# A change to a kernel

A Trainium2 kernel in Tile for eight cores. Each change is traced through the code before it is run; then its result is given, and at the end why.

## The inputs

From the reference program:

~~~python
D_MODEL = 1024
BATCH = 1
SEQ = 512
DEPTH = 1
MIX_WIDTH = D_MODEL
CONV_WIDTH = MIX_WIDTH // 2
CONV_GROUPS = 8
CONV_K = 3
MLSTM_HEADS = 4
MLSTM_V_DIM = (MIX_WIDTH - CONV_WIDTH) // MLSTM_HEADS
MLSTM_QK_DIM = MLSTM_V_DIM // 2
CHUNK = 128
D_FF = 2816
FFN_RESIDUAL_SCALE = 0.5
EPS = 1e-6
NEG_INF = -1e30
IN_SIZES = (CONV_WIDTH, CONV_WIDTH, CONV_WIDTH,
            MLSTM_HEADS * MLSTM_QK_DIM, MLSTM_HEADS * MLSTM_QK_DIM,
            MLSTM_HEADS * MLSTM_V_DIM, MLSTM_HEADS * MLSTM_V_DIM,
            2 * MLSTM_HEADS, 2 * MLSTM_HEADS)
W_IN_COLS = sum(IN_SIZES)
kernel_name = "hybrid_conv_mlstm_macaron_sandwich_encoder"
_drawn_inputs = setup_float32
def setup_float32(seed: int = 0) -> dict:
    key = jax.random.key(0)
    ks = jax.random.split(key, 20)
    H = MLSTM_HEADS
    def nrm(k, shape, scale):
        return jax.random.normal(k, shape, jnp.float32) * scale
    def gain(k, n):
        return 1.0 + 0.05 * jax.random.normal(k, (DEPTH, n), jnp.float32)
    f_bias = jnp.tile(jnp.linspace(3.0, 6.0, H, dtype=jnp.float32), 2)[None, :] + nrm(ks[12], (DEPTH, 2 * H), 0.1)
    return {
        'x': jax.random.normal(ks[0], (BATCH, SEQ, D_MODEL), jnp.float32),
        'norm_ffn1_pre': gain(ks[1], D_MODEL),
        'norm_ffn1_post': gain(ks[2], D_MODEL),
        'w_ffn1_in': nrm(ks[3], (DEPTH, D_MODEL, 2 * D_FF), D_MODEL ** -0.5),
        'w_ffn1_out': nrm(ks[4], (DEPTH, D_FF, D_MODEL), D_FF ** -0.5),
        'norm_mix_pre': gain(ks[5], D_MODEL),
        'norm_mix_post': gain(ks[6], D_MODEL),
        'w_mix_in': nrm(ks[7], (DEPTH, D_MODEL, W_IN_COLS), D_MODEL ** -0.5),
        'conv_w': nrm(ks[8], (DEPTH, CONV_K, CONV_WIDTH), CONV_K ** -0.5),
        'conv_b': nrm(ks[9], (DEPTH, CONV_WIDTH), 0.02),
        'gate_i_bias': nrm(ks[10], (DEPTH, 2 * H), 0.1),
        'gate_f_bias': f_bias,
        'mlstm_norm': gain(ks[11], H * MLSTM_V_DIM),
        'w_mix_out': nrm(ks[13], (DEPTH, MIX_WIDTH, D_MODEL), MIX_WIDTH ** -0.5),
        'norm_ffn2_pre': gain(ks[14], D_MODEL),
        'norm_ffn2_post': gain(ks[15], D_MODEL),
        'w_ffn2_in': nrm(ks[16], (DEPTH, D_MODEL, 2 * D_FF), D_MODEL ** -0.5),
        'w_ffn2_out': nrm(ks[17], (DEPTH, D_FF, D_MODEL), D_FF ** -0.5),
    }
def setup_float32(seed=0):
    import zlib
    import numpy as np
    out = dict(_drawn_inputs(seed))
    spreads = {}
    factors = {'conv_b': 4.499, 'gate_i_bias': 8.0, 'mlstm_norm': 3.206, 'norm_ffn2_post': 3.637}
    for name, (base, spread) in spreads.items():
        noise = np.random.default_rng([zlib.crc32(name.encode()), seed]).standard_normal(out[name].shape)
        drawn = base * np.exp(spread * noise) if base else spread * noise
        out[name] = __import__('jax').numpy.asarray(drawn.astype(out[name].dtype))
    for name, factor in factors.items():
        out[name] = (out[name] * factor).astype(out[name].dtype)
    return out
def setup_inputs():
    return {k: jnp.asarray(v).astype(jnp.bfloat16) for k, v in setup_float32(0).items()}
~~~

## The kernel

This version passes the check below. Parts that the changes do not touch are left out, as marked.

~~~python
import concourse.bass as bass
from concourse import mybir
from concourse.masks import make_identity
BF = mybir.dt.bfloat16
F32 = mybir.dt.float32
I32 = mybir.dt.int32
ALU = mybir.AluOpType
ACT = mybir.ActivationFunctionType
ET = mybir.EngineType
AX = mybir.AxisListType
G8 = [list(range(8))]
EPS = 1e-6
D = 1024
FF = 352
MS = [128, 128, 96]
LNSET = "natural_log_exp_and_others"
SILUSET = "silu_and_others"
DOUBLE = {
    "hT", "sg", "gs", "ur", "pnsq", "pnl", "pnr", "pn_z", "prsq", "prl", "prr", "pr_g", "pr_xn0", "pr_xn1", "E", "den", "hx", "hh", "hs", "hj",
    "hl", "hr", "yt", "xb", "xf0", "xf1", "cgs", "eo_", "fn_xs", "fn_l", "fn_ss", "fn_r",
}
def input_shard_spec():
    r = ("core_a", "core_b", "hbm")
    return {"w_ffn1_out": (None, r, None), "w_ffn2_out": (None, r, None)}
class K:
    def __init__(self, tc, ins, outs):
        self.tc, self.nc, self.ins, self.out = tc, tc.nc, ins, outs[0]
    def pt(self, tag, shape, dtype=F32):
        return self.psum.tile(shape, dtype, name=f"ps_{tag}", tag=tag, bufs=6 if tag == "big" else 2)
    def wt(self, name, shape, dtype=F32):
        return self.work.tile(shape, dtype, name=name, tag=name, bufs=2 if name in DOUBLE else 1)
    def ct(self, name, shape, dtype=F32):
        return self.const.tile(shape, dtype, name=name)
    def warm(self, n, tag="big"):
        for _ in range(n):
            p = self.pt(tag, [128, 512])
            self.nc.tensor.matmul(p[:], lhsT=self.onesb[:], rhs=self.wz[:], start=True, stop=True)
    def load_ffn_in(self, name, tile, ks):
        w = self.ins[name]
        for k in ks:
            for gu in range(2):
                src = w[0, 256 * k : 256 * (k + 1), bass.ds(self.pid * FF + gu * 2816, FF)]
                self.nc.sync.dma_start(out=tile[:, 2 * k : 2 * k + 2, gu, :], in_=src.rearrange("(k p) f -> p k f", p=128))
    def load_ffn_out(self, name, tile):
        nc, w = self.nc, self.ins[name]
        nc.sync.dma_start(out=tile[:, 0:2, :], in_=w[0, 0:256, :].rearrange("(k p) f -> p k f", p=128))
        nc.sync.dma_start(out=tile[0:96, 2, :], in_=w[0, 256:352, :])
    def ldx(self, c, hfs):
        for hf in hfs:
            r = 384 - 128 * c if hf else 128 * c
            self.nc.sync.dma_start(out=self.xt[c][hf][:], in_=self.ins["x"][0, r : r + 128, :])
    def load_x(self):
        self.xt = [[self.ct(f"xt{c}{hf}", [128, D], BF) for hf in range(2)] for c in range(2)]
        self.vg = self.ct("vg", [8, 128], BF)
        self.nc.scalar.dma_start(out=self.vg[:], in_=self.ins["norm_ffn1_pre"][0, :].rearrange("(f p) -> f p", p=128))
        self.ldx(0, (0, 1))
        self.ldx(1, (0,))
    def loads(self):
# ... lines 59 to 73 left out
        rows = ["norm_ffn1_post", "norm_mix_pre", "norm_mix_post", "norm_ffn2_pre", "norm_ffn2_post"]
# ... lines 75 to 82 left out
        wm = ins["w_mix_in"]
        def cols(dst, col, n):
            nc.sync.dma_start(out=dst, in_=wm[0, :, bass.ds(col, n)].rearrange("(k p) f -> p k f", p=128))
        self.wall = self.ct("wall", [128, 8, 260], BF)
# ... lines 87 to 96 left out
    def loads_late(self):
        nc, h = self.nc, self.h
        nc.vector.memset(self.wo[:, :, 0:1], 0.0)
        nc.vector.memset(self.wmo[:, :, 0:1], 0.0)
        wm = self.ins["w_mix_in"]
        for dst, col in ((self.wo[:], h * 128 + 2560),):
            nc.sync.dma_start(out=dst, in_=wm[0, :, bass.ds(col, 128)].rearrange("(k p) f -> p k f", p=128))
        for j in range(2):
            nc.sync.dma_start(out=self.wmo[:, j, :], in_=self.ins["w_mix_out"][0, bass.ds(h * 128 + 512 * j, 128), :])
    def loads2(self):
        nc = self.nc
        nc.vector.memset(self.w1i[:, :, :, 0:1], 0.0)
        nc.vector.memset(self.w1o[:, :, 0:1], 0.0)
        self.load_ffn_in("w_ffn2_in", self.w1i, range(4))
        self.load_ffn_out("w_ffn2_out", self.w1o)
    def consts(self):
# ... lines 113 to 120 left out
        nc.vector.memset(self.eps[:], EPS)
        self.ident = self.ct("ident", [128, 128], F32)
        self.rev = self.ct("rev", [128, 128], F32)
        for t, pat, base, cm in ((self.ident, 1, 0, -1), (self.rev, 1, -127, 1)):
            nc.gpsimd.affine_select(
                out=t[:], in_=self.ones[:], pattern=[[pat, 128]], compare_op=ALU.is_equal, fill=0.0, base=base, channel_multiplier=cm
            )
        self.identb = self.ct("identb", [128, 128], BF)
        nc.vector.tensor_copy(self.identb[:], self.ident[:])
        self.revb = self.ct("revb", [128, 128], BF)
        nc.vector.tensor_copy(self.revb[:], self.rev[:])
    def setup_small(self):
        nc = self.nc
        self.pidv = nc.vector.partition_id()
        self.half = nc.tensor.partition_id() % 2
        pv = self.pt("small", [128, 64], BF)
        nc.tensor.transpose(pv[:], self.vr[:], self.identb[0:64, 0:64])
        self.vec = self.ct("vec", [128, 64], F32)
        nc.vector.tensor_copy(self.vec[:], pv[:])
        nc.vector.tensor_scalar(self.vec[:, 0:8], self.vec[:, 0:8], 0.5, None, ALU.mult)
        nc.vector.tensor_scalar(self.vec[:, 32:40], self.vec[:, 32:40], 0.5, None, ALU.mult)
        po = self.pt("small", [128, 8, 64], BF)
        for f in range(8):
            nc.tensor.transpose(po[:, f, :], self.xo[:, 128 * f : 128 * f + 128], self.identb[0:64, 0:64])
        self.xT = [self.ct(f"xT0_{c}", [128, 8, 32], F32) for c in range(2)]
        for c in range(2):
            nc.vector.tensor_copy(self.xT[c][:, :, 0:16], po[:, :, 32 * c : 32 * c + 16])
            nc.vector.tensor_copy(self.xT[c][:, :, 16:32], po[:, :, 32 * c + 16 : 32 * c + 32][:, :, ::-1])
    def setup_mixer(self):
        nc = self.nc
        g = nc.gpsimd
        def sel(dst, src, pat, base, cm):
            g.affine_select(out=dst, in_=src, pattern=[[pat, 128]], compare_op=ALU.is_ge, fill=0.0, base=base, channel_multiplier=cm)
        neg1 = self.ct("neg1", [128, 128], BF)
        g.memset(neg1[:], -1.0)
        self.tri = {}
        for n, st, b in (("U", 1, 0), ("L", -1, 0), ("S", -1, -1)):
            self.tri[n] = self.ct("tri" + n, [128, 128], BF)
            sel(self.tri[n][:], self.onesb[:], st, b, -st)
        self.rowm = {}
        for n, src, st, b, cm in (("X", neg1, 1, 0, -1), ("O", self.onesb, -1, -1, 1), ("Y", neg1, 1, -127, 1)):
            t = self.rowm[n] = self.ct("rowm" + n, [128, 2, 128], BF)
            k = 1 if n == "O" else 0
            sel(t[:, k, :], src[:], st, b, cm)
            g.memset(t[:, 1 - k, :], 1.0 if n == "O" else -1.0)
        self.neg = self.ct("neg", [128, 256], F32)
        g.memset(self.neg[:], -3e38)
        self.e0 = self.ct("e0", [128, 1], F32)
        g.memset(self.e0[:], 0.0)
        g.memset(self.e0[0:1, :], 1.0)
        self.lf = self.ct("g_lf", [128, 3, 3], F32)
        g.memset(self.lf[:], 0.0)
        self.u = self.ct("u", [128, 258], BF)
        g.memset(self.u[:, 0:1], 0.0)
        self.v1 = self.ct("v1", [128, 4, 130], BF)
        g.memset(self.v1[:, :, 128:130], 1.0)
    def setup_mixer2(self):
        nc = self.nc
        h, half = self.pidv // 2, self.pidv % 2
        xsel = [half * 4 + h, (1 - half) * 4 + h]
        self.gb = self.ct("gb", [128, 4], F32)
        for j in range(4):
            c = xsel[j % 2] + 8 * (j // 2)
            nc.vector.tensor_copy(self.wall[:, :, 256 + j : 257 + j], self.wg[:, :, bass.ds(c, 1)])
            nc.vector.tensor_copy(self.gb[:, j : j + 1], self.gball[:, bass.ds(c, 1)])
        self.cw = self.ct("cw", [128, 3], F32)
        nc.vector.tensor_copy(self.cw[:, 0:1], self.vec[:, bass.ds(half * 2 + 40, 1)])
        nc.vector.tensor_copy(self.cw[:, 1:2], self.vec[:, 41:42])
        nc.vector.tensor_copy(self.cw[:, 2:3], self.vec[:, bass.ds(42 - half * 2, 1)])
        self.dg = self.ct("dg", [128, 3, 128], BF)
        for i in range(3):
            nc.gpsimd.tensor_scalar(self.dg[:, i, :], self.identb[:], self.cw[:, i : i + 1], None, ALU.mult)
    def rsqrt_act(self, ss, name, n, shape):
        nc = self.nc
        l = self.wt(name + "l", shape)
        nc.scalar.activation(l[:], ss, ACT.Ln, bias=self.eps[:], scale=1.0 / n)
        r = self.wt(name + "r", shape)
        nc.scalar.activation(r[:], l[:], ACT.Exp, scale=-0.5)
        return r
    def g1(self):
        nc = self.nc
        pg = self.pt("small", [128, 8], BF)
        nc.tensor.transpose(pg[:], self.vg[:], self.identb[0:8, 0:8])
        self.g1c = self.ct("g1c", [128, 8], F32)
        nc.vector.tensor_copy(self.g1c[:], pg[:])
# ... lines 206 to 209 left out
        for hf in range(2):
# ... lines 211 to 217 left out
        for i, (hf, f0, n, pt) in enumerate(parts):
# ... lines 219 to 231 left out
    def sums(self, c):
        nc = self.nc
        ss = self.wt("fn_ss", [128, 2])
        j = [self.wt(f"fn_j{hf}", [128, D], BF) for hf in range(2)]
        x0, x1 = self.xt[c]
        nc.vector.tensor_tensor_reduce(
            out=j[1][:], in0=x1[:], in1=x1[:], scale=1.0, scalar=0.0, op0=ALU.mult, op1=ALU.add, accum_out=ss[:, 1:2]
        )
        nc.scalar.activation(j[0][:], x0[:], ACT.Square, accum_out=ss[:, 0:1])
        return self.rsqrt_act(ss[:], "fn_", D, [128, 2])
    def glu(self, j, pg, pu, hT, rb):
        nc = self.nc
        m = MS[j]
        sg = self.wt("sg", [128, 256], F32)
# ... lines 246 to 248 left out
        else:
# ... lines 250 to 254 left out
            nc.vector.tensor_tensor(hT[0:m, j, :], ur[0:m, :], sg[0:m, :], ALU.mult)
    def ffn(self, xn, wi, wo, send, kouter=None, rha=False, evac="vsvs", rb=None):
        nc = self.nc
        hT = self.wt("hT", [128, 3, 256], BF)
        if kouter is not None:
            ps = [[self.pt("big", [128, 256]) for _ in range(2)] for _ in range(3)]
            def mm(j, gu, k):
                m = MS[j]
                nc.tensor.matmul(
                    ps[j][gu][0:m, :], lhsT=wi[:, k, gu, 128 * j : 128 * j + m], rhs=xn(k), start=k == 0, stop=k == 7
                )
# ... lines 266 to 293 left out
        for f2 in range(4):
# ... lines 295 to 312 left out
            yield
    def exchange(self, parts, stream, **pattern):
        with self.tc.collective(replica_groups=G8, shared_outs=[d for d, _ in parts], sems=len(parts), stream=stream) as cc:
            ns = [cc.remote_dma_broadcast_einops(d, s, remote_sem=sem, **pattern) for (d, s), sem in zip(parts, cc.sems)]
            for (d, _), sem, n in zip(parts, cc.sems, ns):
                cc.wait_inc(sem, n, acquire=[d])
    def a2a(self, recv, send, stream):
        self.exchange(
            [(r[:], s[:].rearrange("p s f a -> p s (f a)")) for r, s in zip(recv, send)], stream, rearrange="R P S F -> S P R F"
        )
    def reduce8(self, recv):
        y = self.pt("small", [128, 8, 32])
        for g in range(2):
            for r in range(8):
                self.nc.tensor.matmul(
                    y[:, 4 * g : 4 * g + 4, :],
                    lhsT=self.identb[:],
                    rhs=recv[g][:, r, :].rearrange("p (f a) -> p f a", a=32),
                    start=r == 0,
                    stop=r == 7,
                )
        return y
    def reduce4(self, recv):
        y = self.pt("small", [128, 8, 32])
        for hf in range(2):
            for i in range(4):
                self.nc.tensor.matmul(
                    y[:, :, 16 * hf : 16 * hf + 16],
                    lhsT=self.identb[:],
                    rhs=recv[0][:, 2 * i + hf, :].rearrange("p (f a) -> p f a", a=16),
                    start=i == 0,
                    stop=i == 3,
                )
        return y
    def vecb(self, i):
        return self.vec[:, 8 * i : 8 * i + 8].unsqueeze(2).broadcast_to([128, 8, 32])
    def featsum(self, sq):
        ss = self.pt("small", [128, 32])
        for f in range(8):
            self.nc.tensor.matmul(ss[:], lhsT=self.onesb[:], rhs=sq[:, f, :], start=f == 0, stop=f == 7)
        return ss
    def chain(self, c, reduce, recv, gpost, gpre, rsqrt, dst, last=False, rows=None):
        nc = self.nc
        y = reduce(recv)
        sq = self.wt("pnsq", [128, 8, 32], BF)
        nc.scalar.activation(sq[:], y[:], ACT.Square)
        z = self.wt("pn_z", [128, 8, 32])
        nc.vector.tensor_tensor(z[:], y[:], self.vecb(gpost), ALU.mult)
        yield
        ss = self.featsum(sq)
        r = rsqrt(ss[:], "pn", D, [128, 32])
        rb = r[:].unsqueeze(1).broadcast_to([128, 8, 32])
        nc.vector.tensor_tensor(z[:], z[:], rb, ALU.mult)
        if last:
            if c == 1:
                self.warm(4)
            xb = self.wt("xb", [128, 8, 32], BF)
            nc.vector.tensor_tensor(xb[:, :, 0:16], z[:, :, 0:16], self.xT[c][:, :, 0:16], ALU.add)
            nc.vector.tensor_tensor(xb[:, :, 16:32][:, :, ::-1], z[:, :, 16:32], self.xT[c][:, :, 16:32], ALU.add)
            yield
            pf = self.pt("small", [32, 8, 128], BF)
            for f in range(8):
                nc.tensor.transpose(pf[:, f, :], xb[:, f, :], self.identb[:])
            xf = [self.wt(f"xf{g}", [32, 512], BF) for g in range(2)]
            nc.vector.tensor_copy(xf[0][:], pf[:, 0:4, :].rearrange("p f c -> p (f c)"))
            nc.scalar.copy(xf[1][:], pf[:, 4:8, :].rearrange("p f c -> p (f c)"))
            out = self.out
            self.exchange([(dst[g][:], xf[g][:]) for g in range(2)], c, repeat="R P F -> S P R F")
            for g in range(2):
                o = out[0, 128 * c : 128 * c + 128, 512 * g : 512 * g + 512].rearrange("(r a) d -> a r d", a=16)
                nc.sync.dma_start(out=o, in_=dst[g][0:16, :, :])
                o = out[0, 384 - 128 * c : 512 - 128 * c, 512 * g : 512 * g + 512].rearrange("(r a) d -> a r d", a=16)
                nc.sync.dma_start(out=o[:, ::-1, :], in_=dst[g][16:32, :, :])
            yield
            return
        x1 = self.ct(f"x1_{c}_{gpost}", [128, 8, 32])
        nc.vector.tensor_tensor(x1[:], z[:], self.xT[c][:], ALU.add)
        self.xT[c] = x1
        if rows is not None:
            xn = [self.wt(f"pr_xn{g}", [128, 4, 32], BF) for g in range(2)]
            for g in range(2):
                gv = self.vec[:, 8 * gpre + 4 * g : 8 * gpre + 4 * g + 4].unsqueeze(2).broadcast_to([128, 4, 32])
                nc.vector.tensor_tensor(xn[g][:], x1[:, 4 * g : 4 * g + 4, :], gv, ALU.mult)
            self.exchange([(dst[g], xn[g][:].rearrange("p f a -> p (f a)")) for g in range(2)], c, repeat="R P F -> S P R F")
            sq = self.wt("prsq", [128, 8, 32], BF)
            nc.scalar.activation(sq[:], x1[:], ACT.Square)
            yield
            ss = self.featsum(sq)
            r = rsqrt(ss[:], "pr", D, [128, 32])
            self.exchange([(rows[:], r[:])], 2, repeat="R P F -> S P R F")
            yield
            return
        yield
        sq = self.wt("prsq", [128, 8, 32], BF)
        nc.scalar.activation(sq[:], x1[:], ACT.Square)
        xg = self.wt("pr_g", [128, 8, 32])
        nc.vector.tensor_tensor(xg[:], x1[:], self.vecb(gpre), ALU.mult)
        yield
        ss = self.featsum(sq)
        r = rsqrt(ss[:], "pr", D, [128, 32])
        xn = [self.wt(f"pr_xn{g}", [128, 4, 32], BF) for g in range(2)]
        for g in range(2):
            nc.vector.tensor_tensor(
                xn[g][:], xg[:, 4 * g : 4 * g + 4, :], r[:].unsqueeze(1).broadcast_to([128, 4, 32]), ALU.mult
            )
        yield
        if gpost == 0:
            self.exchange(
                [(dst[g], xn[g][:].rearrange("p f (h a) -> p (f h) a", a=16)) for g in range(2)], c, repeat="R P F a -> S P F (R a)"
            )
        else:
            self.exchange([(dst[g], xn[g][:].rearrange("p f a -> p (f a)")) for g in range(2)], c, repeat="R P F -> S P R F")
        yield
    def own(self, c, k):
        return self.xm[c][k // 4][:, bass.ds(self.half + 2 * (k % 4), 1), :].rearrange("p h t -> p (h t)")
    def oth(self, c, k):
        return self.xm[c][k // 4][:, bass.ds(2 * (k % 4) + 1 - self.half, 1), :].rearrange("p h t -> p (h t)")
    def mx_v(self, c):
        nc = self.nc
        po = self.pt("big", [128, 196])
        for k in range(8):
            nc.tensor.matmul(po[:], lhsT=self.oth(c, k), rhs=self.wall[:, k, 64:260], start=k == 0, stop=k == 7)
        pv = self.pt("big", [128, 132])
        for k in range(8):
            nc.tensor.matmul(pv[:], lhsT=self.own(c, k), rhs=self.wall[:, k, 128:260], start=k == 0, stop=k == 7)
        nc.vector.tensor_tensor(self.Gt[:, 2 + c, :], po[:, 192:196], self.gb[:], ALU.add)
        nc.vector.tensor_tensor(self.Gt[:, c, :], pv[:, 128:132], self.gb[:], ALU.add)
        def evac():
            nc.scalar.copy(self.v1[:, 2 + c, 0:128], po[:, 64:192])
            nc.scalar.copy(self.v1[:, c, 0:128], pv[:, 0:128])
            nc.vector.tensor_copy(self.kO[:, c, :], po[:, 0:64])
        return evac
    def mx_kq(self, c):
        nc = self.nc
        p = self.pt("big", [128, 128])
        for k in range(8):
            nc.tensor.matmul(p[:], lhsT=self.wall[:, k, 0:128], rhs=self.own(c, k), start=k == 0, stop=k == 7)
        def evac():
            nc.vector.tensor_copy(self.kT[:, c, :], p[64:128, :])
            nc.scalar.activation(self.qT[:, c, :], p[0:64, :], ACT.Copy, scale=0.125)
        return evac
    def mx_conv_mm(self, c):
        nc = self.nc
        n = 129 if c else 128
        pa = self.pt("big", [128, 129])
        cgs = self.wt("cgs", [128, 129])
        for j in (1, 2, 0):
            if j == 2:
                pb = self.pt("big", [128, 2, 129])
            p = pa[:] if j == 1 else pb[:, j // 2, :]
            for k in range(8):
                nc.tensor.matmul(p[:, 0:128], lhsT=self.wconv[:, k, j, :], rhs=self.own(c, k), start=k == 0, stop=k == 7)
            if c and j:
                for k in range(8):
                    nc.tensor.matmul(
                        p[:, 128:129], lhsT=self.wconv[:, k, j, :], rhs=self.oth(c, k)[:, 127:128], start=k == 0, stop=k == 7
                    )
            if j == 1:
                nc.scalar.copy(cgs[:, 0:n], p[:, 0:n])
            yield
        nc.vector.tensor_tensor(self.u[:, 128 * c + 1 : 128 * c + 1 + n], pb[:, 1, 0:n], cgs[:, 0:n], ALU.mult)
        nc.scalar.copy(self.bgs[:, c, :], pb[:, 0, 0:128])
        yield
    def mx_conv_taps(self):
        pcv = self.pt("small", [128, 256])
        for i in range(3):
            self.nc.tensor.matmul(pcv[:], lhsT=self.dg[:, i, :], rhs=self.u[:, i : i + 256], start=i == 0, stop=i == 2)
        self.nc.vector.scalar_tensor_tensor(
            self.ycT[:].rearrange("p c t -> p (c t)"), pcv[:], self.vec[:, 43:44], self.bgs[:].rearrange("p c t -> p (c t)"), ALU.add, ALU.mult
        )
    def mx_o(self, c):
        nc = self.nc
        p = self.pt("big", [128, 128])
        for k in range(8):
            nc.tensor.matmul(p[:], lhsT=self.own(c, k), rhs=self.wo[:, k, :], start=k == 0, stop=k == 7)
        def evac():
            so = self.so[:, c, :]
            nc.scalar.activation(so, p[:], ACT.Exp, scale=-1.0)
            nc.scalar.activation(so, so, ACT.Ln, bias=1.0)
            nc.scalar.activation(so, so, ACT.Exp, scale=-1.0)
        return evac
    def mixer_alloc(self):
        self.Gt = self.ct("Gt", [128, 4, 4])
        self.kO = self.ct("kO", [128, 2, 64])
        self.kT = self.ct("kT", [64, 2, 128], BF)
        self.qT = self.ct("qT", [64, 2, 128], BF)
        self.bgs = self.ct("bgs", [128, 2, 128])
        self.ycT = self.ct("ycT", [128, 2, 128], BF)
        self.so = self.ct("so", [128, 2, 128])
        self.ymT = self.ct("ymT", [128, 2, 128], BF)
    def mixer(self, send):
        nc = self.nc
        Gt, lf, v1 = self.Gt, self.lf, self.v1
        ev = self.mx_v(1)
        evk = self.mx_kq(1)
        f_ = Gt[:, :, 2:4]
        na = self.wt("g_na", [128, 4, 2])
        nc.vector.scalar_tensor_tensor(na[:], f_, -1.0, f_, ALU.mult, ALU.min)
        nc.scalar.activation(na[:], na[:], ACT.Exp)
        nc.scalar.activation(na[:], na[:], ACT.Ln, bias=1.0)
        ih = self.wt("g_ih", [128, 2, 4, 2], BF)
        nc.vector.tensor_copy(ih[:, 0], Gt[:, :, 0:2])
        nc.vector.tensor_tensor(ih[:, 1], Gt[:, :, 0:2], ih[:, 0], ALU.subtract)
        evk()
        nc.vector.scalar_tensor_tensor(lf[:, 0, 0:2][:, ::-1], Gt[:, 0:2, 2], 0.0, na[:, 0:2, 0], ALU.min, ALU.subtract)
        nc.vector.scalar_tensor_tensor(
            lf[:, 1:3, 0:2],
            Gt[:, :, 3].rearrange("p (g c) -> p g c", g=2),
            0.0,
            na[:, :, 1].rearrange("p (g c) -> p g c", g=2),
            ALU.min,
            ALU.subtract,
        )
        lh = self.wt("g_lh", [128, 2, 3, 3], BF)
        nc.vector.tensor_copy(lh[:, 0], lf[:])
        nc.vector.tensor_tensor(lh[:, 1], lf[:], lh[:, 0], ALU.subtract)
        ev()
        cm = self.mx_conv_mm(1)
        def col(t, *ix):
            return t[(slice(None),) + ix].broadcast_to([128, 128])
        def row_i(blocks, d, idm):
            r = self.pt("big", [128, 256])
            for i, b in enumerate(blocks):
                for hl in range(2):
                    nc.tensor.matmul(
                        r[:, 128 * i : 128 * i + 128], lhsT=col(ih, hl, b, slice(d, d + 1)), rhs=idm[:], start=i + hl == 0, stop=False
                    )
            return r
        def row_f(r, n, g, k1, c1, c2):
            m = self.rowm[n]
            for hl in range(2):
                nc.tensor.matmul(
                    r[:, 128 * k1 : 128 * k1 + 128], lhsT=col(lh, hl, g, slice(c1, c1 + 1)), rhs=m[:, 1 if n == "O" else 0, :], start=False, stop=False
                )
            for hl in range(2):
                nc.tensor.matmul(
                    r[:], lhsT=col(lh, hl, g, slice(c2, c2 + 1)), rhs=m[:].rearrange("p k t -> p (k t)"), start=False, stop=hl == 1
                )
        rx = row_i((0, 1), 0, self.identb)
        next(cm)
        St = self.pt("big", [128, 2, 256])
        for s in range(2):
            nc.tensor.matmul(St[:, s, :], lhsT=self.kT[:, s, :], rhs=self.qT[:].rearrange("p c t -> p (c t)"), start=True, stop=True)
        row_f(rx, "X", 0, 1, 0, 1)
        B = self.pt("small", [128, 3, 2])
        for g, m in enumerate("ULS"):
            for hl in range(2):
                nc.tensor.matmul(B[:, g, :], lhsT=self.tri[m][:], rhs=lh[:, hl, g, 0:2], start=g + hl == 0, stop=False)
# ... lines 561 to 570 left out
        SX = self.wt("SX", [128, 2, 128])
        SY = self.wt("SY", [128, 2, 128])
        def mask(dst, n):
            nc.vector.tensor_tensor(dst[:], sd, self.tri[n][:].unsqueeze(1).broadcast_to([128, 2, 128]), ALU.mult)
        mask(SX, "U")
        MX = self.wt("MX", [128, 256])
        MY = self.wt("MY", [128, 256])
# ... lines 578 to 592 left out
        def expb(e, src, bias):
            nc.scalar.activation(e, src, ACT.Exp, bias=bias, scale=-1.0)
        EX = self.wt("EX", [128, 3, 128])
        EY = self.wt("EY", [128, 3, 128])
# ... lines 597 to 608 left out
        PX = self.wt("PX", [128, 3, 128], BF)
        PY = self.wt("PY", [128, 3, 128], BF)
        def pmul(P, E, S, off):
            nc.vector.scalar_tensor_tensor(P[:, 0:3:2, :], E[:, 0:3:2, :], 1.0, S[:], ALU.min, ALU.mult)
            nc.vector.scalar_tensor_tensor(P[:, 1, :], E[:, 1, :], 1.0, off, ALU.min, ALU.mult)
# ... lines 614 to 625 left out
        C = self.pt("small", [64, 130])
# ... lines 627 to 635 left out
        nc.scalar.activation(emf, emf, ACT.Exp, scale=-1.0)
# ... lines 637 to 652 left out
        T = range(2)
# ... lines 654 to 662 left out
        den = [self.wt("den", [128, 2]) for t in T]
        hx = [self.wt("hx", [128, 128]) for t in T]
        hh = [self.wt("hh", [128, 128]) for t in T]
        hs = [self.wt("hs", [128, 1]) for t in T]
        hj = [self.wt("hj", [128, 128], BF) for t in T]
# ... lines 668 to 675 left out
        for t in T:
            nc.vector.scalar_tensor_tensor(hh[t][:], pns[t][:, 1, 0:128], den[t][:, 1:2], hx[t][:], ALU.mult, ALU.add)
        nc.scalar.activation(hj[0][:], hh[0][:], ACT.Square, accum_out=hs[0][:])
        nc.vector.tensor_tensor_reduce(
            out=hj[1][:], in0=hh[1][:], in1=hh[1][:], scale=1.0, scalar=0.0, op0=ALU.mult, op1=ALU.add, accum_out=hs[1][:]
        )
        hr = [self.rsqrt_act(hs[t][:], "h", 128, [128, 1]) for t in T]
        py = [None, None]
        for t in T:
            nc.vector.scalar_tensor_tensor(yt[t][:], hh[t][:], hr[t][:], self.so[:, t, :], ALU.mult, ALU.mult)
            py[t] = self.pt("small", [128, 128], BF)
            nc.tensor.transpose(py[t][:], yt[t][:], self.identb[:])
        for t in T:
            nc.vector.tensor_scalar(self.ymT[:, t, :], py[t][:], self.vec[:, 44:45], None, ALU.mult)
        for t in T:
            for g in range(2):
                po = pos[2 * t + g]
                for e in range(4):
                    f = 4 * g + e
                    nc.tensor.matmul(po[:, e, :], lhsT=self.wmo[:, 1, 128 * f : 128 * f + 128], rhs=self.ymT[:, t, :], start=False, stop=e == 3)
                src = po[:].rearrange("p e (s a) -> p e s a", a=16)
                dst = send[t][:, :, 4 * g : 4 * g + 4, :].rearrange("p s f a -> p f s a")
                if g == 0:
                    nc.vector.tensor_copy(dst, src)
                else:
                    nc.scalar.copy(dst, src)
            self.a2a([self.rm[t]], [send[t]], t)
            self.warm(1, "small")
        self.loads2()
    def run(self):
        tc, nc = self.tc, self.nc
        with tc.sbuf_pool(name="const", bufs=1) as self.const, tc.sbuf_pool(name="work", bufs=1) as self.work, tc.psum_pool(
            name="psum", bufs=1
        ) as self.psum, tc.manual_schedule(engines={ET.PE, ET.Activation, ET.DVE, ET.Pool, ET.SP}):
            self.body()
    def body(self):
        tc, nc = self.tc, self.nc
        self.load_x()
        self.pid = nc.sync.partition_id()
        self.h = self.pid // 2
        self.pidp = nc.gpsimd.partition_id()
        nc.scalar.preload_act_table_set(LNSET)
        self.consts()
        self.loads()
        self.x0n = [self.ct(f"x0n{c}", [128, 8, 256], BF) for c in range(2)]
        self.xm = [[self.ct(f"xm{c}{g}", [128, 8, 128], BF) for g in range(2)] for c in range(2)]
        mk = lambda n: [self.ct(f"{n}{g}", [128, 8, 8, 16], BF) for g in range(2)]
        rk = lambda n: [self.ct(f"{n}{g}", [128, 8, 128], BF) for g in range(2)]
        send = [mk(f"s{c}") for c in range(2)]
        recv = [rk(f"r{c}") for c in range(2)]
        sm = [self.ct(f"sm{c}", [128, 8, 8, 16], BF) for c in range(2)]
        self.rm = [self.ct(f"rm{c}", [128, 8, 128], BF) for c in range(2)]
        x2 = [[self.x0n[c][:, 4 * g : 4 * g + 4, :].rearrange("p k t -> p (k t)").rearrange("p (r x) -> p r x", r=8) for g in range(2)] for c in range(2)]
        fin = [[self.ct(f"fin{c}{g}", [32, 8, 512], BF) for g in range(2)] for c in range(2)]
        self.mixer_alloc()
        def drain(g):
            for _ in g:
                pass
        def steps(g, n):
            for _ in range(n):
                next(g)
# ... lines 737 to 741 left out
        rs0 = self.sums(0)
        def rows():
            pr = self.pt("small", [128, 256])
            for hf in range(2):
                nc.tensor.matmul(
                    pr[:, 128 * hf : 128 * hf + 128],
                    lhsT=rs0[:, hf : hf + 1].broadcast_to([128, 128]),
                    rhs=(self.rev if hf else self.ident)[:],
                    start=True,
                    stop=True,
                )
            rs1 = self.sums(1)
            nc.scalar.preload_act_table_set(SILUSET)
            rb = self.wt("rb", [128, 256])
            nc.vector.tensor_copy(rb[:], pr[:])
            xs = []
            for hf in range(2):
                t = self.wt("fn_xs", [128, D], BF)
                nc.vector.tensor_scalar(t[:], self.xt[1][hf][:], rs1[:, hf : hf + 1], None, ALU.mult)
                xs.append(t)
            return rb, lambda: drain(self.transposed(1, xs))
        f0 = self.ffn(lambda k: self.x0n[0][:, k, :], self.w1i, self.w1o, send[0], rows)
        f = self.ffn(lambda k: self.x0n[1][:, k, :], self.w1i, self.w1o, send[1], evac="vsss")
        next(f0)
        steps(f, 4)
        drain(f0)
        self.a2a(recv[0], send[0], 0)
        self.setup_small()
        self.setup_mixer()
        self.setup_mixer2()
        self.loads_late()
        ch = self.chain(0, self.reduce8, recv[0], 0, 1, self.rsqrt_act, [d[:] for d in self.xm[0]])
        steps(f, 2)
        nc.scalar.preload_act_table_set(LNSET)
        next(ch)
        steps(f, 1)
        next(ch)
        steps(f, 3)
        self.a2a(recv[1], send[1], 1)
        next(ch)
        next(ch)
        next(ch)
        ch = self.chain(1, self.reduce8, recv[1], 0, 1, self.rsqrt_act, [d[:] for d in self.xm[1]])
        self.warm(6)
        next(ch)
        self.warm(1)
        next(ch)
        next(ch)
        ev = self.mx_v(0)
        next(ch)
        next(ch)
        ev()
        self.mx_kq(0)()
        drain(self.mx_conv_mm(0))
        self.mx_o(0)()
        self.mixer(sm)
        rb = self.ct("rb2", [128, 8, 32])
        c0 = self.chain(0, self.reduce4, [self.rm[0]], 2, 3, self.rsqrt_act, x2[0], rows=rb)
        c1 = self.chain(1, self.reduce4, [self.rm[1]], 2, 3, self.rsqrt_act, x2[1])
        next(c0)
        self.warm(1)
        next(c0)
        next(c1)
        self.warm(2)
        next(c0)
        next(c1)
        self.warm(3)
        next(c1)
        def xk(c):
            return lambda k: x2[c][k // 4][:, :, 32 * (k % 4) : 32 * (k % 4) + 32]
        f0 = self.ffn(xk(0), self.w1i, self.w1o, send[0], rha=True, rb=rb[:].rearrange("p r a -> p (r a)"))
        f = self.ffn(xk(1), self.w1i, self.w1o, send[1], rha=True, evac="vsss")
        steps(f0, 1)
        next(c1)
        next(c1)
        nc.scalar.preload_act_table_set(SILUSET)
        steps(f0, 5)
        steps(f, 1)
        drain(f0)
        self.a2a(recv[0], send[0], 0)
        ch = self.chain(0, self.reduce8, recv[0], 4, None, self.rsqrt_act, fin[0], last=True)
        steps(f, 5)
        nc.scalar.preload_act_table_set(LNSET)
        next(ch)
        steps(f, 1)
        next(ch)
        steps(f, 3)
        self.a2a(recv[1], send[1], 1)
        next(ch)
        self.warm(6)
        drain(self.chain(1, self.reduce8, recv[1], 4, None, self.rsqrt_act, fin[1], last=True))
def kernel(tc, ins, outs):
    K(tc, ins, outs).run()
~~~

## The check

Each version is built for the chip and then run in the instruction-level simulator with its race detector on. The run must end, and the outputs must be finite and agree with the reference within bounds. A version can fail by a data race, a semaphore race, a deadlock, NaN or inf, wrong values, a read of memory that it has not written, or a refusal by the build. The simulator fills memory that was never written with NaN and refuses most reads of bytes that still belong to an earlier tile. Tile gives a tile its slot at its first write; tiles of one tag take their slots in the order in which the code first writes them, while other ready work may be reordered; a deadlock over slots is found when the kernel is built.

## Change 1, to the kernel above

~~~diff
--- before.py
+++ after.py
@@ -16,7 +16,7 @@
 LNSET = "natural_log_exp_and_others"
 SILUSET = "silu_and_others"
 DOUBLE = {
-    "hT", "sg", "gs", "ur", "pnsq", "pnl", "pnr", "pn_z", "prsq", "prl", "prr", "pr_g", "pr_xn0", "pr_xn1", "E", "den", "hx", "hh", "hs", "hj",
+    "hT", "sg", "gs", "ur", "pnsq", "pnl", "pnr", "pn_z", "pn_xg", "pn_zg", "rsq", "ur_c", "bg_c", "prsq", "prl", "prr", "pr_g", "pr_xn0", "pr_xn1", "E", "den", "hx", "hh", "hs", "hj",
     "hl", "hr", "yt", "xb", "xf0", "xf1", "cgs", "eo_", "fn_xs", "fn_l", "fn_ss", "fn_r",
 }
 def input_shard_spec():
@@ -139,6 +139,9 @@
         nc.vector.tensor_copy(self.vec[:], pv[:])
         nc.vector.tensor_scalar(self.vec[:, 0:8], self.vec[:, 0:8], 0.5, None, ALU.mult)
         nc.vector.tensor_scalar(self.vec[:, 32:40], self.vec[:, 32:40], 0.5, None, ALU.mult)
+        self.vec2 = self.ct("vec2", [128, 16], F32)
+        v = self.vec[:, 0:32].rearrange("p (a b f) -> p a b f", a=2, b=2)
+        nc.vector.tensor_tensor(self.vec2[:].rearrange("p (a f) -> p a f", a=2), v[:, :, 0, :], v[:, :, 1, :], ALU.mult)
         po = self.pt("small", [128, 8, 64], BF)
         for f in range(8):
             nc.tensor.transpose(po[:, f, :], self.xo[:, 128 * f : 128 * f + 128], self.identb[0:64, 0:64])
@@ -351,7 +354,45 @@
         for f in range(8):
             self.nc.tensor.matmul(ss[:], lhsT=self.onesb[:], rhs=sq[:, f, :], start=f == 0, stop=f == 7)
         return ss
-    def chain(self, c, reduce, recv, gpost, gpre, rsqrt, dst, last=False, rows=None):
+    def chain_rows(self, c, reduce, recv, gpost, gpre, dst, rows):
+        nc = self.nc
+        xT = self.xT[c]
+        xg = self.wt("pn_xg", [128, 8, 32])
+        nc.vector.tensor_tensor(xg[:], xT[:], self.vecb(gpre), ALU.mult)
+        y = reduce(recv)
+        sq = self.wt("pnsq", [128, 8, 32], BF)
+        nc.scalar.activation(sq[:], y[:], ACT.Square)
+        zg = self.wt("pn_zg", [128, 8, 32])
+        z = self.wt("pn_z", [128, 8, 32])
+        v2 = self.vec2[:, 4 * gpost : 4 * gpost + 8].unsqueeze(2).broadcast_to([128, 8, 32])
+        nc.vector.tensor_tensor(zg[:], y[:], v2, ALU.mult)
+        nc.vector.tensor_tensor(z[:], y[:], self.vecb(gpost), ALU.mult)
+        yield
+        ss = self.featsum(sq)
+        r = self.rsqrt_act(ss[:], "pn", D, [128, 32])
+        xn = [self.wt(f"pr_xn{g}", [128, 4, 32], BF) for g in range(2)]
+        for g in range(2):
+            fs = slice(4 * g, 4 * g + 4)
+            nc.vector.tensor_tensor(zg[:, fs, :], zg[:, fs, :], r[:].unsqueeze(1).broadcast_to([128, 4, 32]), ALU.mult)
+            nc.vector.tensor_tensor(xn[g][:], zg[:, fs, :], xg[:, fs, :], ALU.add)
+        if gpost == 0:
+            self.exchange(
+                [(dst[g], xn[g][:].rearrange("p f (h a) -> p (f h) a", a=16)) for g in range(2)], c, repeat="R P F a -> S P F (R a)"
+            )
+        else:
+            self.exchange([(dst[g], xn[g][:].rearrange("p f a -> p (f a)")) for g in range(2)], c, repeat="R P F -> S P R F")
+        nc.vector.tensor_tensor(z[:], z[:], r[:].unsqueeze(1).broadcast_to([128, 8, 32]), ALU.mult)
+        x1 = self.xT[c] = self.ct(f"x1_{c}_{gpost}", [128, 8, 32])
+        nc.vector.tensor_tensor(x1[:], z[:], xT[:], ALU.add)
+        yield
+        sq = self.wt("prsq", [128, 8, 32], BF)
+        nc.scalar.activation(sq[:], x1[:], ACT.Square)
+        yield
+        ss = self.featsum(sq)
+        r = self.rsqrt_act(ss[:], "pr", D, [128, 32])
+        self.exchange([(rows[:], r[:])], 2, repeat="R P F -> S P R F")
+        yield
+    def chain(self, c, reduce, recv, gpost, gpre, rsqrt, dst, last=False):
         nc = self.nc
         y = reduce(recv)
         sq = self.wt("pnsq", [128, 8, 32], BF)
@@ -388,20 +429,6 @@
         x1 = self.ct(f"x1_{c}_{gpost}", [128, 8, 32])
         nc.vector.tensor_tensor(x1[:], z[:], self.xT[c][:], ALU.add)
         self.xT[c] = x1
-        if rows is not None:
-            xn = [self.wt(f"pr_xn{g}", [128, 4, 32], BF) for g in range(2)]
-            for g in range(2):
-                gv = self.vec[:, 8 * gpre + 4 * g : 8 * gpre + 4 * g + 4].unsqueeze(2).broadcast_to([128, 4, 32])
-                nc.vector.tensor_tensor(xn[g][:], x1[:, 4 * g : 4 * g + 4, :], gv, ALU.mult)
-            self.exchange([(dst[g], xn[g][:].rearrange("p f a -> p (f a)")) for g in range(2)], c, repeat="R P F -> S P R F")
-            sq = self.wt("prsq", [128, 8, 32], BF)
-            nc.scalar.activation(sq[:], x1[:], ACT.Square)
-            yield
-            ss = self.featsum(sq)
-            r = rsqrt(ss[:], "pr", D, [128, 32])
-            self.exchange([(rows[:], r[:])], 2, repeat="R P F -> S P R F")
-            yield
-            return
         yield
         sq = self.wt("prsq", [128, 8, 32], BF)
         nc.scalar.activation(sq[:], x1[:], ACT.Square)
@@ -416,44 +443,55 @@
                 xn[g][:], xg[:, 4 * g : 4 * g + 4, :], r[:].unsqueeze(1).broadcast_to([128, 4, 32]), ALU.mult
             )
         yield
-        if gpost == 0:
-            self.exchange(
-                [(dst[g], xn[g][:].rearrange("p f (h a) -> p (f h) a", a=16)) for g in range(2)], c, repeat="R P F a -> S P F (R a)"
-            )
-        else:
-            self.exchange([(dst[g], xn[g][:].rearrange("p f a -> p (f a)")) for g in range(2)], c, repeat="R P F -> S P R F")
+        self.exchange([(dst[g], xn[g][:].rearrange("p f a -> p (f a)")) for g in range(2)], c, repeat="R P F -> S P R F")
         yield
     def own(self, c, k):
         return self.xm[c][k // 4][:, bass.ds(self.half + 2 * (k % 4), 1), :].rearrange("p h t -> p (h t)")
     def oth(self, c, k):
         return self.xm[c][k // 4][:, bass.ds(2 * (k % 4) + 1 - self.half, 1), :].rearrange("p h t -> p (h t)")
-    def mx_v(self, c):
+    def rows(self, c, half, ps=slice(None)):
+        return self.rw[c][ps, :, bass.ds(half * 16, 16)]
+    def mx_vkq(self, c):
         nc = self.nc
         po = self.pt("big", [128, 196])
-        for k in range(8):
-            nc.tensor.matmul(po[:], lhsT=self.oth(c, k), rhs=self.wall[:, k, 64:260], start=k == 0, stop=k == 7)
         pv = self.pt("big", [128, 132])
-        for k in range(8):
-            nc.tensor.matmul(pv[:], lhsT=self.own(c, k), rhs=self.wall[:, k, 128:260], start=k == 0, stop=k == 7)
-        nc.vector.tensor_tensor(self.Gt[:, 2 + c, :], po[:, 192:196], self.gb[:], ALU.add)
-        nc.vector.tensor_tensor(self.Gt[:, c, :], pv[:, 128:132], self.gb[:], ALU.add)
-        def evac():
-            nc.scalar.copy(self.v1[:, 2 + c, 0:128], po[:, 64:192])
-            nc.scalar.copy(self.v1[:, c, 0:128], pv[:, 0:128])
-            nc.vector.tensor_copy(self.kO[:, c, :], po[:, 0:64])
-        return evac
-    def mx_kq(self, c):
-        nc = self.nc
         p = self.pt("big", [128, 128])
-        for k in range(8):
-            nc.tensor.matmul(p[:], lhsT=self.wall[:, k, 0:128], rhs=self.own(c, k), start=k == 0, stop=k == 7)
-        def evac():
-            nc.vector.tensor_copy(self.kT[:, c, :], p[64:128, :])
-            nc.scalar.activation(self.qT[:, c, :], p[0:64, :], ACT.Copy, scale=0.125)
-        return evac
+        for ks in (range(4), range(4, 8)):
+            for k in ks:
+                nc.tensor.matmul(po[:], lhsT=self.oth(c, k), rhs=self.wall[:, k, 64:260], start=k == 0, stop=k == 7)
+            for k in ks:
+                nc.tensor.matmul(pv[:], lhsT=self.own(c, k), rhs=self.wall[:, k, 128:260], start=k == 0, stop=k == 7)
+            for k in ks:
+                nc.tensor.matmul(p[:], lhsT=self.wall[:, k, 0:128], rhs=self.own(c, k), start=k == 0, stop=k == 7)
+        yield
+        pc = self.pt("small", [128, 2])
+        for i, hf in enumerate((self.half, 1 - self.half)):
+            nc.tensor.matmul(pc[:, i : i + 1], lhsT=self.rows(c, hf), rhs=self.e0[:], start=True, stop=True)
+        rc = self.rc[c] = self.ct(f"rc{c}", [128, 2])
+        nc.vector.tensor_copy(rc[:], pc[:])
+        nc.vector.scalar_tensor_tensor(self.Gt[:, 2 + c, :], po[:, 192:196], rc[:, 1:2], self.gb[:], ALU.mult, ALU.add)
+        nc.vector.scalar_tensor_tensor(self.Gt[:, c, :], pv[:, 128:132], rc[:, 0:1], self.gb[:], ALU.mult, ALU.add)
+        yield
+        half = self.pidv % 2
+        s3 = lambda t: t.rearrange("p (r a) -> p r a", a=16)
+        nc.vector.tensor_tensor(s3(self.kT[:, c, :]), s3(p[64:128, :]), self.rows(c, half, slice(64, 128)), ALU.mult)
+        nc.vector.scalar_tensor_tensor(s3(self.qT[:, c, :]), s3(p[0:64, :]), 0.125, self.rows(c, half, slice(0, 64)), ALU.mult, ALU.mult)
+        yield
+        nc.scalar.activation(self.v1[:, 2 + c, 0:128], po[:, 64:192], ACT.Copy, scale=rc[:, 1:2])
+        nc.scalar.activation(self.v1[:, c, 0:128], pv[:, 0:128], ACT.Copy, scale=rc[:, 0:1])
+        nc.vector.tensor_scalar(self.kO[:, c, :], po[:, 0:64], rc[:, 1:2], None, ALU.mult)
+        nc.gpsimd.tensor_scalar(self.nrc[:, c : c + 1], rc[:, 0:1], -1.0, None, ALU.mult)
+        yield
     def mx_conv_mm(self, c):
         nc = self.nc
         n = 129 if c else 128
+        half = self.pidp % 2
+        rsq = self.wt("rsq", [128, 129])
+        s3 = lambda t: t.rearrange("p (r a) -> p r a", a=16)
+        nc.gpsimd.tensor_tensor(s3(rsq[:, 0:128]), self.rows(c, half), self.rows(c, half), ALU.mult)
+        if c:
+            o = self.rw[c][:, 7, bass.ds(31 - 16 * half, 1)]
+            nc.gpsimd.tensor_tensor(rsq[:, 128:129], o, o, ALU.mult)
         pa = self.pt("big", [128, 129])
         cgs = self.wt("cgs", [128, 129])
         for j in (1, 2, 0):
@@ -470,8 +508,12 @@
             if j == 1:
                 nc.scalar.copy(cgs[:, 0:n], p[:, 0:n])
             yield
-        nc.vector.tensor_tensor(self.u[:, 128 * c + 1 : 128 * c + 1 + n], pb[:, 1, 0:n], cgs[:, 0:n], ALU.mult)
-        nc.scalar.copy(self.bgs[:, c, :], pb[:, 0, 0:128])
+        ur = self.wt("ur_c", [128, 129])
+        nc.vector.tensor_tensor(ur[:, 0:n], pb[:, 1, 0:n], cgs[:, 0:n], ALU.mult)
+        nc.gpsimd.tensor_tensor(self.u[:, 128 * c + 1 : 128 * c + 1 + n], ur[:, 0:n], rsq[:, 0:n], ALU.mult)
+        bg = self.wt("bg_c", [128, 128])
+        nc.scalar.copy(bg[:], pb[:, 0, 0:128])
+        nc.gpsimd.tensor_tensor(s3(self.bgs[:, c, :]), s3(bg[:]), self.rows(c, half), ALU.mult)
         yield
     def mx_conv_taps(self):
         pcv = self.pt("small", [128, 256])
@@ -487,12 +529,15 @@
             nc.tensor.matmul(p[:], lhsT=self.own(c, k), rhs=self.wo[:, k, :], start=k == 0, stop=k == 7)
         def evac():
             so = self.so[:, c, :]
-            nc.scalar.activation(so, p[:], ACT.Exp, scale=-1.0)
+            nc.scalar.activation(so, p[:], ACT.Exp, scale=self.nrc[:, c : c + 1])
             nc.scalar.activation(so, so, ACT.Ln, bias=1.0)
             nc.scalar.activation(so, so, ACT.Exp, scale=-1.0)
         return evac
     def mixer_alloc(self):
         self.Gt = self.ct("Gt", [128, 4, 4])
+        self.rw = [self.ct(f"rw{c}", [128, 8, 32]) for c in range(2)]
+        self.rc = [None, None]
+        self.nrc = self.ct("nrc", [128, 2])
         self.kO = self.ct("kO", [128, 2, 64])
         self.kT = self.ct("kT", [64, 2, 128], BF)
         self.qT = self.ct("qT", [64, 2, 128], BF)
@@ -503,8 +548,9 @@
     def mixer(self, send):
         nc = self.nc
         Gt, lf, v1 = self.Gt, self.lf, self.v1
-        ev = self.mx_v(1)
-        evk = self.mx_kq(1)
+        pr = self.mx_vkq(1)
+        next(pr)
+        next(pr)
         f_ = Gt[:, :, 2:4]
         na = self.wt("g_na", [128, 4, 2])
         nc.vector.scalar_tensor_tensor(na[:], f_, -1.0, f_, ALU.mult, ALU.min)
@@ -513,7 +559,7 @@
         ih = self.wt("g_ih", [128, 2, 4, 2], BF)
         nc.vector.tensor_copy(ih[:, 0], Gt[:, :, 0:2])
         nc.vector.tensor_tensor(ih[:, 1], Gt[:, :, 0:2], ih[:, 0], ALU.subtract)
-        evk()
+        next(pr)
         nc.vector.scalar_tensor_tensor(lf[:, 0, 0:2][:, ::-1], Gt[:, 0:2, 2], 0.0, na[:, 0:2, 0], ALU.min, ALU.subtract)
         nc.vector.scalar_tensor_tensor(
             lf[:, 1:3, 0:2],
@@ -526,7 +572,8 @@
         lh = self.wt("g_lh", [128, 2, 3, 3], BF)
         nc.vector.tensor_copy(lh[:, 0], lf[:])
         nc.vector.tensor_tensor(lh[:, 1], lf[:], lh[:, 0], ALU.subtract)
-        ev()
+        self.loads2()
+        next(pr)
         cm = self.mx_conv_mm(1)
         def col(t, *ix):
             return t[(slice(None),) + ix].broadcast_to([128, 128])
@@ -701,7 +748,6 @@
                     nc.scalar.copy(dst, src)
             self.a2a([self.rm[t]], [send[t]], t)
             self.warm(1, "small")
-        self.loads2()
     def run(self):
         tc, nc = self.tc, self.nc
         with tc.sbuf_pool(name="const", bufs=1) as self.const, tc.sbuf_pool(name="work", bufs=1) as self.work, tc.psum_pool(
@@ -770,7 +816,7 @@
         self.setup_mixer()
         self.setup_mixer2()
         self.loads_late()
-        ch = self.chain(0, self.reduce8, recv[0], 0, 1, self.rsqrt_act, [d[:] for d in self.xm[0]])
+        ch = self.chain_rows(0, self.reduce8, recv[0], 0, 1, [d[:] for d in self.xm[0]], self.rw[0])
         steps(f, 2)
         nc.scalar.preload_act_table_set(LNSET)
         next(ch)
@@ -780,29 +826,28 @@
         self.a2a(recv[1], send[1], 1)
         next(ch)
         next(ch)
-        next(ch)
-        ch = self.chain(1, self.reduce8, recv[1], 0, 1, self.rsqrt_act, [d[:] for d in self.xm[1]])
+        ch = self.chain_rows(1, self.reduce8, recv[1], 0, 1, [d[:] for d in self.xm[1]], self.rw[1])
         self.warm(6)
         next(ch)
         self.warm(1)
         next(ch)
-        next(ch)
-        ev = self.mx_v(0)
-        next(ch)
-        next(ch)
-        ev()
-        self.mx_kq(0)()
+        p0 = self.mx_vkq(0)
+        next(p0)
+        next(ch)
+        next(ch)
+        drain(p0)
         drain(self.mx_conv_mm(0))
         self.mx_o(0)()
         self.mixer(sm)
         rb = self.ct("rb2", [128, 8, 32])
-        c0 = self.chain(0, self.reduce4, [self.rm[0]], 2, 3, self.rsqrt_act, x2[0], rows=rb)
+        c0 = self.chain_rows(0, self.reduce4, [self.rm[0]], 2, 3, x2[0], rb)
         c1 = self.chain(1, self.reduce4, [self.rm[1]], 2, 3, self.rsqrt_act, x2[1])
         next(c0)
         self.warm(1)
         next(c0)
         next(c1)
         self.warm(2)
+        next(c0)
         next(c0)
         next(c1)
         self.warm(3)
~~~

### Trace

1. The diff, hunk by hunk.
 - `DOUBLE` gains `pn_xg`, `pn_zg`, `rsq`, `ur_c`, `bg_c` (two slots each).
 - `setup_small` adds `vec2` [128, 16].
 - New `chain_rows` replaces the `rows` branch of `chain`. It broadcasts unnormalised `xn` first and sends the per-token factor `r` later, on stream 2.
 - `chain` loses its `gpost == 0` branch.
 - `mx_v` and `mx_kq` become the generator `mx_vkq`: PSUM `po`, `pv`, `p` (big) and `pc` (small).
 - `mx_conv_mm` and `mx_o` apply `r` afterwards.
 - `mixer_alloc` adds `rw`, `rc`, `nrc`.
 - `loads2` moves forward, into the middle of `mixer`.
 - `body` gets new `next` counts.

2. `vec2`. With `a=2, b=2, f=8`, it holds vec[0:8]·vec[8:16] in columns 0:8 and vec[16:24]·vec[24:32] in columns 8:16. `4 * gpost` gives 0 for gpost 0 and 8 for gpost 2, which are exactly these pairs (0,1) and (2,3). The 0.5 factor on vec[:, 0:8] is applied two lines earlier on the same engine with a tracked dependency, so it is included.

3. Algebra of `chain_rows`. `zg` = y·post·pre·r and `xg` = xT·pre, so `xn` = (y·post·r + xT)·pre = x1·pre. That is the old `xn` without the second factor. Each consumer must now multiply by it; step 6 checks them.

4. Yield counts.
 - `chain_rows` yields after `z`, after `x1`, after `prsq` and after the rows exchange: 4.
 - Chain 0 gets next, next, next, next. Chain 1 gets two, then `next(p0)`, then two. `c0` gets four, the added `next(c0)` included.
 - `c1` is still `chain`, with 5 yields: three nexts, then two.
 - `mx_vkq` yields 4 times. `p0` is stepped once and drained, and `pr` gets four `next`s.
 - `rw[0]` and `rw[1]` are therefore both emitted as written before `drain(p0)` and `mixer`. No read of `rw` precedes its writer.

5. Token order in `rw`. Is `rows(c, half)` aligned with `own`? `xm` is filled as `S P F (R a)` with F=(f h), so `own` has token t = 16·R + a of one half. `rw[c]` is [128, 8, 32], rank R with 32 = (h a). `bass.ds(half * 16, 16)` gives [8, 16], iterated R then a: the same order. The halo is `oth(...)[:, 127:128]`, meaning R=7, a=15 of half 1−half, at column 16·(1−half)+15 = 31 − 16·half. That is the index written. All orders agree.

6. Consumers of the unnormalised `xm`.
 - `Gt` scales `po` by `rc[:, 1:2]` and `pv` by `rc[:, 0:1]`, then adds `gb`.
 - `v1` and `kO` use the same columns.
 - `kT` is multiplied by rows 64:128 and `qT` by 0.125·rows 0:64.
 - `u` is a product of two projections and takes `rsq` = r². `bgs` takes r.
 - `so` takes Exp with scale −r through `nrc`.
 That covers every consumer whose lines are printed.

7. `pc`. `lhsT=self.rows(c, hf)` is [128, 8, 16], 128 stationary columns with K=128; `e0` has 1 in partition 0 and 0 elsewhere. Output m is r at partition 0 for token m. Does partition 0 carry the right value? `featsum` uses an all-ones stationary operand, so each partition has the same sum. The two matmuls write different columns of one bank, each with start=True and neither accumulated onto afterwards. A cleared written-bit does not change data, as the Trainium skill's PSUM page states, so column 0 survives.

8. A three-dimensional stationary operand: is it accepted? Free size is 8·16 = 128 and partition is dim 0. `own` already gives a register-offset stationary operand, and `xk` gives a [128, 8, 32] moving operand against a flat output. No printed line contradicts acceptance, though no printed line shows a strided stationary one either; a small doubt remains.

9. PSUM groups. `po`, `pv`, `p` interleave in k halves, 0–3 then 4–7. Each tile is padded to its own bank, so a start in one does not clear bits in another. Big has 6 slots: three held by `mx_vkq`, with the two `next(ch)` calls in between taking only small. All four `mx_vkq` stages are emitted before `mx_conv_mm` takes `pa`, so po, pv, p have their last readers queued before further big tiles. `pc` is copied out at once; small has 2 slots and the chain's `ss` is consumed before it. No slot cycle.

10. Work slots. `pn_xg`, `pn_zg`, `pn_z`, `pr_xn` have two each. `c0` and `c1` overlap with one live tile each, and `c1` takes no `pn_xg`. `rsq`, `ur_c`, `bg_c` occur once per c. Growth is about 9.5 KiB per partition. The large printed tiles (`fin` 32 KiB, weights about 35 KiB, exchange buffers about 45 KiB) leave wide room under 208 KiB.

11. Operand legality.
 - GpSimd: `rsq`, `u`, `bgs` and `nrc` read only SBUF; `pb` is read by DVE and ACT first, into `ur_c` and `bg_c`. The no-PSUM rule holds.
 - DVE: `kT` has one PSUM input at partition 64 and one SBUF input at 64, so there is never a pair of SBUF inputs in different quadrants.
 - ACT: Copy takes a [128,1] scale pointer, and the Trainium skill's ScalarE page allows scale as a per-partition operand.
 - Register offsets come from each engine's own id: `self.half` on PE, `pidv` on DVE, `pidp` on Pool.

12. GpSimd order. `u` is now written by Pool from DVE's `ur_c`. Within `mx_conv_mm` its neighbours on Pool are `rsq` before and `bgs` after; cores could overlap, but every operand of a core lies in its own 16 partitions, and Tile adds the semaphores. The taps matmul reads `u` under a tracked dependency.

13. Stream 2 is now used three times: `rw[0]`, `rw[1]`, `rb2`. Could a fast core's second increment satisfy a slow core's first wait? Destinations differ, each used once. The semaphores come from `tc.collective`, and streams 0 and 1 already repeat: `recv[0]` then `xm[0]` on stream 0. The same ordering mechanism serves stream 2. All cores issue the exchanges in one program order, so no cross-core cycle appears.

14. `loads2` earlier. It overwrites `w1i` and `w1o`. The first-layer `f` has had 4+2+1+3 = 10 steps and its `send[1]` is already exchanged, so the PE reads are emitted earlier; the DVE memsets take the WAR wait and the DMAs follow the memsets. The second-layer `ffn` comes later.

15. Weighing. No certain fault was found. The riskiest new access is the DVE, PE and Pool read of `rw[c]`, filled remotely. It is closed by `cc.wait_inc(sem, n, acquire=[d])` in the exchange emitted by the fourth `next`. Residual doubt lies with the strided stationary operand and with collective internals. The forecast is a pass.

Verdict before the run: it passes the check (chance of passing: 80 in 100).

### Result

The version was refused by the build.

~~~text
AssertionError: matmul: the stationary operand (lhsT) lowers to [[256, 128], [32, 8], [1, 16]], which must be a [K, M] pattern with exactly one free dimension (got 3 dims including the partition dim); slice or rearrange lhsT so its free dims merge (the compiler back end: "RHS AP can only have one free dimension")
~~~

## Trying a fix

Step 8 of the trace named this operand and let it pass. `rw[c]` is `[128, 8, 32]`, so `self.rows(c, hf)` keeps the `[32, 8]` and `[1, 16]` of the message as two free dims; 16 elements at a step of 32 cannot merge. The repair must give `pc` 128 contiguous tokens.

~~~diff
--- before.py
+++ after.py
@@ -465,7 +465,10 @@
                 nc.tensor.matmul(p[:], lhsT=self.wall[:, k, 0:128], rhs=self.own(c, k), start=k == 0, stop=k == 7)
         yield
+        rt = self.wt("rt_c", [128, 2, 128])
+        nc.vector.tensor_copy(rt[:].rearrange("p h (r a) -> p h r a", a=16), self.rw[c][:].rearrange("p r (h a) -> p h r a", a=16))
         pc = self.pt("small", [128, 2])
         for i, hf in enumerate((self.half, 1 - self.half)):
-            nc.tensor.matmul(pc[:, i : i + 1], lhsT=self.rows(c, hf), rhs=self.e0[:], start=True, stop=True)
+            lt = rt[:, bass.ds(hf, 1), :].rearrange("p h t -> p (h t)")
+            nc.tensor.matmul(pc[:, i : i + 1], lhsT=lt, rhs=self.e0[:], start=True, stop=True)
         rc = self.rc[c] = self.ct(f"rc{c}", [128, 2])
         nc.vector.tensor_copy(rc[:], pc[:])
~~~

The copy writes each half as 128 contiguous tokens in rank-then-token order, and the stationary slice merges to one free dim as in `own`. The tile takes 1 KiB per partition in one slot; its second writing waits for the first two matmuls, which need nothing later. The other strided reads of `rw` are elementwise operands. What the build's refusal may have hidden, the three exchanges on stream 2 above all, is the main remaining risk. A pass is more likely than not. Chance of passing: 72 in 100.

The patched version was refused by the build.

~~~text
AssertionError: a register-held lhsT / LDWEIGHTS address is not supported with float32 operands
~~~

### A second try, on top of the first

The first fault is gone: the message no longer speaks of free dims. It shows one that the stride had hidden and that the first patch kept. `rt` is float32 like `rw[c]`, and `bass.ds(hf, 1)` takes `hf` from `self.half`, which comes from `nc.tensor.partition_id()`. The address of `lhsT=lt` is thus held in a register while its operand is float32, and the build refuses that pair. Change 1 had both properties in `self.rows(c, hf)`. The printed operands `own` and `oth` use registers too, but on bfloat16 tiles, and `rs0` is float32 at a fixed address. The repair can pick the half before the matmul without rounding the factor. DVE already reads `rw[c]` at a register offset for `kT` and `qT`, so its copy can put the own half in slot 0 and the other in slot 1.

~~~diff
--- before.py
+++ after.py
@@ -466,9 +466,10 @@
         yield
         rt = self.wt("rt_c", [128, 2, 128])
-        nc.vector.tensor_copy(rt[:].rearrange("p h (r a) -> p h r a", a=16), self.rw[c][:].rearrange("p r (h a) -> p h r a", a=16))
+        hv = self.pidv % 2
+        for i, hf in enumerate((hv, 1 - hv)):
+            nc.vector.tensor_copy(rt[:, i, :].rearrange("p (r a) -> p r a", a=16), self.rows(c, hf))
         pc = self.pt("small", [128, 2])
-        for i, hf in enumerate((self.half, 1 - self.half)):
-            lt = rt[:, bass.ds(hf, 1), :].rearrange("p h t -> p (h t)")
-            nc.tensor.matmul(pc[:, i : i + 1], lhsT=lt, rhs=self.e0[:], start=True, stop=True)
+        for i in range(2):
+            nc.tensor.matmul(pc[:, i : i + 1], lhsT=rt[:, i, :], rhs=self.e0[:], start=True, stop=True)
         rc = self.rc[c] = self.ct(f"rc{c}", [128, 2])
         nc.vector.tensor_copy(rc[:], pc[:])
~~~

`rt[:, i, :]` is a float32 slice of 128 contiguous tokens at a fixed address, so both refusals are answered. Slot 0 holds the own half and slot 1 the other, which keeps columns 0 and 1 of `rc` as their readers expect. The tile and its one slot stay as they were, with two copies in place of one. A further fault may still be hidden, since neither run reached the simulator: the repeated use of stream 2 is the largest doubt. A pass remains more likely. Chance of passing: 75 in 100.

The patched version passed the check.

The run confirms both halves of the repair: a stationary slice with one free dimension, and a fixed address for the float32 operand. The patch cures the fault for the check; it was not run on a chip. It gives up the direct read of `rw` by the matmuls: two VectorE copies and 1 KiB per partition stand before them. The first try described the view loosely and asked for more than the message does: the view has eight runs of 16 elements with starts 32 elements apart, and one free dimension is enough, contiguous or not, as the broadcast of `rs0` shows. The moved `loads2` and the exchanges on stream 2 passed along with the rest; no run tested either alone.

## Why change 1 failed

Two rules decide the case, and both come from the build's messages. Without `perf_mode=DoubleRow`, which takes a 3D pattern, a stationary operand must lower to a [K, M] pattern with exactly one free dimension. A register may not hold its address while the operands are float32. The build raised the second only after the first had been met.

Before the change no printed stationary operand broke either rule. `own` and `oth` choose one index of `xm` by register, which leaves 128 contiguous elements, and `xm` is bfloat16. The printed float32 one, `rs0[:, hf : hf + 1].broadcast_to([128, 128])`, sits at a fixed address. In the printed lines `rw` was the first float32 tile from which TensorE was to choose a half as its weights.

In the patched version VectorE makes that choice with a register from `pidv`, into a slot whose address is fixed. The factor stays float32, and the column order of `rc` is unchanged: own half first, other half second.

On a chip. The build refuses this version, so no program exists and nothing reaches a chip.

The trace in hindsight. Step 8 asked the right question and closed it badly. It set the view beside `own` and judged it acceptable because the free size is 128 and no printed line contradicted it, leaving "a small doubt".

`own` selects one index of the middle dimension, `bass.ds(self.half + 2 * (k % 4), 1)`, and flattens the result with `rearrange("p h t -> p (h t)")`. `rows` slices the last dimension and cannot be flattened so. `xk` is a moving operand, so it said nothing about a stationary one. Other printed stationary operands, such as `self.onesb[:]` and `wi[:, k, gu, 128 * j : 128 * j + m]`, each have one free dimension; that contrast was available before the run.

The comparison with `own` failed a second time on dtype. Step 8 took it as precedent for "a register-offset stationary operand", but `own` reads bfloat16 and `rw` is float32. For TensorE, step 11 checked only that its register came from its own id, and no operand shape or dtype. Step 15 forecast a pass with the doubt of step 8 still open. The first try fixed the shape and kept the same untested pair of register and float32.

To carry over. When a change makes a new view the `lhsT` of a matmul, write out its [step, count] pairs and check that the free dimensions merge into one. Then check its dtype together with how its address is given: a bfloat16 operand at a register offset is no evidence for a float32 one. A strided `rhs` elsewhere in the kernel is no evidence for it either.
